# A change to a kernel

A Trainium2 kernel in Tile for eight cores. Each change is traced through the code before it is run; then its result is given, and at the end why.

## The inputs

From the reference program:

~~~python
D_MODEL = 2048
BATCH = 1
SEQ = 256
DEPTH = 2
N_MIXERS = 2
BLOCK = 128
NEG_INF = -1e30
RMS_EPS = 1e-6
FOX_HEAD_DIM = 64
FOX_HEADS = D_MODEL // FOX_HEAD_DIM
FOX_WIDTH = FOX_HEADS * FOX_HEAD_DIM
FOX_IN = 4 * FOX_WIDTH + FOX_HEADS
SWA_HEAD_DIM = 64
SWA_Q_HEADS = D_MODEL // SWA_HEAD_DIM
SWA_KV_HEADS = SWA_Q_HEADS // 8
SWA_GROUP = SWA_Q_HEADS // SWA_KV_HEADS
SWA_WINDOW = 128
SWA_WIDTH = SWA_Q_HEADS * SWA_HEAD_DIM
SWA_KV_WIDTH = SWA_KV_HEADS * SWA_HEAD_DIM
SWA_IN = 2 * SWA_WIDTH + 2 * SWA_KV_WIDTH
ROPE_THETA = 500000.0
ROT_DIM = SWA_HEAD_DIM // 4
N_FOX_LAYERS = (DEPTH + 1) // 2
N_SWA_LAYERS = DEPTH // 2
kernel_name = "fox_swa_sink_interleaved_gated_hybrid"
_drawn_inputs = setup_float32
def setup_float32(seed: int = 0) -> dict:
    key = jax.random.key(0)
    ks = jax.random.split(key, 10)
    x = jax.random.normal(ks[0], (BATCH, SEQ, D_MODEL), jnp.float32)
    norm_g = 1.0 + 0.02 * jax.random.normal(ks[1], (DEPTH, D_MODEL), jnp.float32)
    fox_w_in = jax.random.normal(ks[2], (N_FOX_LAYERS, D_MODEL, FOX_IN), jnp.float32) * D_MODEL ** -0.5
    fox_b_f = (jnp.linspace(1.0, 6.0, FOX_HEADS, dtype=jnp.float32)[None, :]
               + 0.1 * jax.random.normal(ks[3], (N_FOX_LAYERS, FOX_HEADS), jnp.float32))
    fox_w_out = jax.random.normal(ks[4], (N_FOX_LAYERS, FOX_WIDTH, D_MODEL), jnp.float32) * FOX_WIDTH ** -0.5
    swa_w_in = jax.random.normal(ks[5], (N_SWA_LAYERS, D_MODEL, SWA_IN), jnp.float32) * D_MODEL ** -0.5
    swa_sinks = 0.5 * jax.random.normal(ks[6], (N_SWA_LAYERS, SWA_Q_HEADS), jnp.float32)
    swa_w_out = jax.random.normal(ks[7], (N_SWA_LAYERS, SWA_WIDTH, D_MODEL), jnp.float32) * SWA_WIDTH ** -0.5
    final_g = 1.0 + 0.02 * jax.random.normal(ks[8], (D_MODEL,), jnp.float32)
    return {"x": x, "norm_g": norm_g, "fox_w_in": fox_w_in, "fox_b_f": fox_b_f,
            "fox_w_out": fox_w_out, "swa_w_in": swa_w_in, "swa_sinks": swa_sinks,
            "swa_w_out": swa_w_out, "final_g": final_g}
def setup_float32(seed=0):
    import zlib
    import numpy as np
    out = dict(_drawn_inputs(seed))
    spreads = {}
    factors = {'norm_g': 6.62, 'swa_sinks': 60.662, 'final_g': 8.166}
    for name, (base, spread) in spreads.items():
        noise = np.random.default_rng([zlib.crc32(name.encode()), seed]).standard_normal(out[name].shape)
        drawn = base * np.exp(spread * noise) if base else spread * noise
        out[name] = __import__('jax').numpy.asarray(drawn.astype(out[name].dtype))
    for name, factor in factors.items():
        out[name] = (out[name] * factor).astype(out[name].dtype)
    return out
def setup_inputs():
    return {k: jnp.asarray(v).astype(jnp.bfloat16) for k, v in setup_float32(0).items()}
~~~

## The kernel

This version passes the check below.

~~~python
import numpy as np
import ml_dtypes
from concourse import mybir, bass
import concourse.tile as tile
BF = mybir.dt.bfloat16
F16 = mybir.dt.float16
F32 = mybir.dt.float32
AF = mybir.ActivationFunctionType
ALU = mybir.AluOpType
AX = mybir.AxisListType
NEG = -1e30
EPS = 1e-6
ALL8 = ("core_a", "core_b", "hbm")
def input_shard_spec():
    return {
        "fox_w_out": (None, None, ALL8),
        "swa_w_out": (None, None, ALL8),
        "final_g": (ALL8,),
        "x": (None, None, ALL8),
        "norm_g": (None, ALL8),
        "fox_b_f": (None, ALL8),
        "swa_sinks": (None, ALL8),
    }
def _consts():
    p = np.arange(128)
    mask_c = np.where(p[None, :] <= p[:, None], 0.0, NEG)
    mask_w = np.where(p[None, :] > p[:, None], 0.0, NEG)
    sel = np.zeros((128, 4))
    for h in range(4):
        for base in (0, 64, 96):
            sel[base + h, h] = -1.0
    tri = (p[:, None] <= p[None, :]).astype(np.float32)
    cb = np.concatenate([mask_c, mask_w, tri, sel], 1).astype(ml_dtypes.bfloat16)
    inv = 500000.0 ** (-np.arange(8, dtype=np.float32) / 8)
    cos = np.zeros((128, 2, 16), np.float32)
    sin = np.zeros((128, 2, 16), np.float32)
    for b in range(2):
        ang = (p + 128 * b).astype(np.float32)[:, None] * inv[None, :].astype(np.float32)
        cos[:, b] = np.concatenate([np.cos(ang), np.cos(ang)], 1)
        sin[:, b] = np.concatenate([-np.sin(ang), np.sin(ang)], 1)
    cf = np.concatenate([cos.reshape(128, 32), sin.reshape(128, 32)], 1).astype(np.float32)
    unit = np.concatenate([np.ones((128, 32)), np.zeros((128, 32))], 1)
    return cb, cf, np.concatenate([cf, unit], 0).astype(np.float32)
def kernel(tc, ins, outs):
    nc = tc.nc
    x_d = ins["x"][0]
    wi1, wi2 = ins["fox_w_in"][0], ins["swa_w_in"][0]
    wo1_d, wo2_d = ins["fox_w_out"][0], ins["swa_w_out"][0]
    out_d = outs[0][0]
    pid = nc.partition_id()
    cb_np, cf_np, cu_np = _consts()
    cb_d = nc.inline_tensor(cb_np, name="cb_tab")
    cf_d = nc.inline_tensor(cf_np, name="cf_tab")
    cu_d = nc.inline_tensor(cu_np, name="cu_tab")
    id_d = nc.inline_tensor(np.eye(128).astype(ml_dtypes.bfloat16), name="id_tab")
    DVE, ACT, POOL, PE = nc.vector, nc.scalar, nc.gpsimd, nc.tensor
    SYNC = mybir.DependencyInfo(mybir.DependencyClass.Sync, mybir.DependencyReason.DATA)
    from contextlib import ExitStack
    with ExitStack() as es:
        P = es.enter_context(tc.sbuf_pool(name="sb", bufs=1))
        PS = es.enter_context(tc.psum_pool(name="ps", bufs=8))
        def sb(shape, dt, name):
            return P.tile(shape, dt, name=name)
        def ps(shape, dt, name):
            return PS.tile(shape, dt, name=name, tag="bank")
        SY, SC = nc.sync, nc.scalar
        es.enter_context(tc.manual_schedule(engines=None))
        x_o = sb([128, 2, 256], BF, "x_o")
        ident = sb([128, 128], BF, "ident")
        gc = sb([128, 4], BF, "gc")
        wfo = sb([128, 2, 32], BF, "wfo")
        bf_b = sb([128, 4], BF, "bf_b")
        cb = sb([128, 388], BF, "cb")
        cf, cu = sb([128, 64], F32, "cf"), sb([128, 64], F32, "cu")
        sk_b = sb([128, 4], BF, "sk_b")
        gf_b = sb([128, 256], BF, "gf_b")
        SY.dma_start(out=x_o[:], in_=x_d.rearrange("(b p) c -> p b c", p=128))
        SC.dma_start(out=ident[:], in_=id_d[:, :])
        SC.dma_start(out=gc[:, 0:2], in_=ins["norm_g"][0].rearrange("(m p) -> p m", p=128))
        SC.dma_start(out=wfo[:], in_=wi1[bass.ds(pid * 256, 256), 8192:8224].rearrange("(m p) c -> p m c", p=128))
        SC.dma_start(out=bf_b[:], in_=ins["fox_b_f"][0].partition_broadcast(128))
        SC.dma_start(out=gc[:, 2:4], in_=ins["norm_g"][1].rearrange("(m p) -> p m", p=128))
        SC.dma_start(out=sk_b[:], in_=ins["swa_sinks"][0].partition_broadcast(128))
        ACT.preload_act_table_set("natural_log_exp_and_others")
        wqk = sb([128, 2, 8, 2, 256], BF, "wqk")
        wv = sb([128, 2, 8, 256], BF, "wv")
        wg = sb([128, 2, 8, 256], BF, "wg")
        wo1 = sb([128, 2, 8, 256], BF, "wo1")
        w2 = sb([128, 2, 8, 320], BF, "w2")
        w2g = sb([128, 2, 8, 256], BF, "w2g")
        wo2 = sb([128, 2, 8, 256], BF, "wo2")
        def rows(w):
            return w.rearrange("(r m p) c -> p m r c", p=128, m=2)
        wq_v = rows(wi1[:, bass.ds(pid * 256, 256)])
        wk_v = rows(wi1[:, bass.ds(pid * 256 + 2048, 256)])
        wv_v = rows(wi1[:, bass.ds(pid * 256 + 4096, 256)])
        wg_v = rows(wi1[:, bass.ds(pid * 256 + 6144, 256)])
        kvh = pid // 2
        q2_v = rows(wi2[:, bass.ds(pid * 256, 256)])
        odd = pid % 2
        u2_v = rows(wi2[:, bass.ds(kvh * 64 + odd * 256 + 2048, 64)])
        g2_v = rows(wi2[:, bass.ds(pid * 256 + 2560, 256)])
        wo1_v, wo2_v = rows(wo1_d), rows(wo2_d)
        quarters = [(m, slice(4 * j, 4 * j + 4)) for m in range(2) for j in range(2)]
        queue = []
        def load(out, in_, behind=None):
            d = SY.dma_start(out=out, in_=in_)
            queue.append(d)
            if behind is None and len(queue) > 4:
                behind = queue[-5]
            if behind is not None:
                tc.add_manual_dep(d.ins, behind.ins.name, SYNC)
        m, s = quarters[0]
        load(wqk[:, m, s, 0, :], wq_v[:, m, s, :])
        load(wqk[:, m, s, 1, :], wk_v[:, m, s, :])
        wz = sb([128, 256], BF, "wz")
        DVE.memset(wz[:], 0.0)
        mask_c, mask_w, tri_b = (cb[:, i * 128:(i + 1) * 128] for i in range(3))
        cosA, sinA = sb([128, 2, 5, 16], F32, "cosA"), sb([128, 2, 5, 16], F32, "sinA")
        mask2 = mask_c.unsqueeze(1).to_broadcast([128, 2, 128])
        mc4 = sb([128, 4, 129], BF, "mc4")
        mw4 = sb([128, 4, 128], BF, "mw4")
        kP = sb([128, 4, 256], F16, "kP")
        vP = sb([128, 2, 4, 128], F16, "vP")
        CT = sb([128, 2, 128], BF, "CT")
        CB = sb([128, 256], BF, "CB")
        k2P = sb([128, 2, 256], F16, "k2P")
        v2P = [sb([128, 4, 64], F16, f"v2P{b}") for b in range(2)]
        mhalf = sb([128, 2], F32, "mhalf")
        ones_b = sb([128, 1], BF, "ones_b")
        ones_w = sb([128, 128], BF, "ones_w")
        ch = sb([128, 128], F16, "ch")
        cmul = sb([128, 2], F32, "cmul")
        cadd = sb([128, 2], F32, "cadd")
        DVE.memset(kP[:], 0.0)
        DVE.memset(vP[:], 0.0)
        DVE.memset(mhalf[:], -0.5)
        DVE.memset(ones_w[:], 1.0)
        DVE.memset(CT[:], 0.0)
        yall1 = [[sb([128, 8, 128], F16, f"yall1_{b}{m}") for m in range(2)] for b in range(2)]
        xall = [[sb([128, 8, 128], F16, f"xall_{b}{m}") for m in range(2)] for b in range(2)]
        yall2 = [[sb([128, 8, 128], F16, f"yall2_{b}{m}") for m in range(2)] for b in range(2)]
        pall = [sb([128, 8, 1], F32, f"pall_{b}") for b in range(2)]
        fall = [[sb([128, 8, 256], BF, "fall_0")], [sb([128, 8, 128], BF, f"fall_1{n}") for n in range(2)]]
        sall = [sb([128, 8, 1 + b], F32, f"sall_{b}") for b in range(2)]
        xT = [sb([128, 8, 256], F16, f"xT_{m}") for m in range(2)]
        fxa = sb([128, 8, 10], F32, "fxa")
        uall = [sb([128, 8, 64], F16, f"uall_{b}") for b in range(2)]
        dests = [*uall, *xT, fxa, *yall1[0], *yall1[1], *xall[0], *xall[1], *pall, *yall2[0], *yall2[1], *fall[0], *fall[1], *sall]
        cc = es.enter_context(tc.collective(replica_groups=[list(range(8))], shared_outs=[d[:] for d in dests], sems=len(dests)))
        sem_of = {id(d): cc.sems[i] for i, d in enumerate(dests)}
        def gather(dst, src, **pattern):
            s = sem_of[id(dst)]
            inc = cc.remote_dma_broadcast_einops(dst[:], src, remote_sem=s, **(pattern or {"repeat": "R p f -> S p R f"}))
            cc.wait_inc(s, inc, acquire=[dst[:]])
        def row_diags(r, n, name):
            hi, lo = sb([128, n], BF, name + "_hi"), sb([128, n], F32, name + "_lo")
            dg = sb([128, n, 2, 128], BF, name + "_dg")
            DVE.tensor_copy(hi[:], r)
            DVE.tensor_tensor(out=lo[:], in0=r, in1=hi[:], op=ALU.subtract)
            hf = sb([128, n], F32, name + "_hf")
            DVE.tensor_copy(hf[:], hi[:])
            for b in range(n):
                for i, c in enumerate((hf, lo)):
                    DVE.tensor_scalar(out=dg[:, b, i, :], in0=ident[:], scalar1=c[:, b:b + 1], scalar2=None, op0=ALU.mult)
            return dg
        def row_mm(dst, dg):
            n = dg.shape[1]
            for b in range(n):
                for i in range(2):
                    PE.matmul(dst[:, b * 128:(b + 1) * 128], lhsT=ones_w[:], rhs=dg[:, b, i, :], start=(b == 0 and i == 0), stop=(b == n - 1 and i == 1))
        warm_ps = ps([128, 256], F32, "warm_ps")
        def warm(n):
            for _ in range(n):
                PE.matmul(warm_ps[:], lhsT=wz[:, 0:128], rhs=wz[:], start=True, stop=True)
        POOL.memset(ones_b[:], 1.0)
        POOL.memset(cmul[:, 0:1], 1.0 / 2048)
        POOL.memset(cmul[:, 1:2], 64.0 / 2048)
        POOL.memset(cadd[:, 0:1], EPS)
        POOL.memset(cadd[:, 1:2], 64.0 * EPS)
        warm(10)
        gT = sb([128, 4], F32, "gT")
        DVE.tensor_copy(gT[:, 0:2], gc[:, 0:2])
        xTo = sb([128, 2, 256], F16, "xTo")
        for m in range(2):
            pt = ps([128, 256], BF, "xtp")
            for b in range(2):
                PE.transpose(pt[:, b * 128:(b + 1) * 128], x_o[:, b, m * 128:(m + 1) * 128], ident[:])
            x_done = DVE.tensor_scalar(out=xTo[:, m, :], in0=pt[:], scalar1=gT[:, m:m + 1], scalar2=None, op0=ALU.mult)
            if m == 0:
                gather(xT[m], xTo[:, m, :])
        warm(9)
        fps = ps([128, 2, 32], F32, "fps")
        for b in range(2):
            for m in range(2):
                PE.matmul(fps[:, b, :], lhsT=xTo[:, m, b * 128:(b + 1) * 128], rhs=wfo[:, m, :], start=m == 0, stop=m == 1)
        fmsg = sb([128, 8, 2, 5], F32, "fmsg")
        ssq = sb([128, 2], F32, "ssq")
        sqj = [sb([128, 256], F32, f"sqj{b}") for b in range(2)]
        ACT.activation(out=sqj[0][:], in_=x_o[:, 0, :], func=AF.Square, accum_out=ssq[:, 0:1])
        DVE.scalar_tensor_tensor(out=sqj[1][:], in0=x_o[:, 1, :], scalar=1.0, in1=x_o[:, 1, :], op0=ALU.mult, op1=ALU.mult, accum_out=ssq[:, 1:2])
        DVE.tensor_copy(fmsg[:, :, :, 4], ssq[:].unsqueeze(1).to_broadcast([128, 8, 2]))
        DVE.tensor_copy(fmsg[:, :, :, 0:4], fps[:].rearrange("p b (s h) -> p s b h", s=8))
        gather(fxa, fmsg[:].rearrange("p s b c -> p s (b c)"), rearrange="R P S F -> S P R F")
        gather(xT[1], xTo[:, 1, :])
        POOL.tensor_copy(ch[:], ident[:])
        m, s = quarters[1]
        load(wqk[:, m, s, 0, :], wq_v[:, m, s, :], x_done)
        load(wqk[:, m, s, 1, :], wk_v[:, m, s, :])
        for m, s in quarters[2:]:
            load(wqk[:, m, s, 0, :], wq_v[:, m, s, :])
            load(wqk[:, m, s, 1, :], wk_v[:, m, s, :])
        SY.dma_start(out=cb[:], in_=cb_d[:, :])
        for w_t, view in ((wv, wv_v), (wg, wg_v), (wo1, wo1_v)):
            for m, s in quarters:
                load(w_t[:, m, s, :], view[:, m, s, :])
        def load_w2(m, behind=None):
            for j in range(2):
                load(w2[:, m, 4 * j:4 * j + 4, 0:256], q2_v[:, m, 4 * j:4 * j + 4, :], behind)
            load(w2[:, m, :, 256:320], u2_v[:, m, :, :], behind)
        load_w2(0)
        SY.dma_start(out=cf[:], in_=cf_d[:, :])
        SY.dma_start(out=cu[:], in_=cu_d[bass.ds(odd * 128, 128), :])
        xg_done = []
        warm(4)
        qps = ps([128, 2, 256], F32, "qps")
        kps = ps([128, 2, 256], F32, "kps")
        def qk_proj(m, rs, between=None):
            for qk, dst in ((0, qps), (1, kps)):
                if qk == 1 and between is not None:
                    between()
                for r in rs:
                    for c in range(2):
                        PE.matmul(dst[:, c, :], lhsT=wqk[:, m, r, qk, c * 128:(c + 1) * 128], rhs=xT[m][:, r, :],
                                  start=(m == 0 and r == 0 and c == 0), stop=(m == 1 and r == 7 and c == 1))
        qk_proj(0, range(4))
        qk_proj(0, range(4, 8))
        fx = sb([128, 2, 5], F32, "fx")
        DVE.tensor_reduce(out=fx[:].rearrange("p b c -> p (b c)"), in_=fxa[:].rearrange("p r c -> p c r"), axis=AX.X, op=ALU.add)
        ms = sb([128, 2], F32, "ms")
        rstd = sb([128, 2], F32, "rstd")
        DVE.tensor_scalar(out=ms[:], in0=fx[:, :, 4], scalar1=1.0 / 2048, scalar2=EPS, op0=ALU.mult, op1=ALU.add)
        POOL.tensor_tensor(out=rstd[:], in0=ms[:], in1=mhalf[:], op=ALU.pow)
        POOL.tensor_copy(mc4[:, :, 0:128], mask_c.unsqueeze(1).to_broadcast([128, 4, 128]))
        POOL.tensor_copy(mc4[:, :, 128], sk_b[:])
        POOL.tensor_copy(mw4[:, :, 1:128], mask_w[:, 1:128].unsqueeze(1).to_broadcast([128, 4, 127]))
        POOL.tensor_copy(mw4[:, :, 0], sk_b[:])
        z = sb([128, 2, 4], F32, "z")
        for b in range(2):
            DVE.scalar_tensor_tensor(out=z[:, b, :], in0=fx[:, b, 0:4], scalar=rstd[:, b:b + 1], in1=bf_b[:], op0=ALU.mult, op1=ALU.add)
        az = sb([128, 2, 4], F32, "az")
        DVE.scalar_tensor_tensor(out=az[:], in0=z[:], scalar=-1.0, in1=z[:], op0=ALU.mult, op1=ALU.min)
        ez = sb([128, 2, 4], F32, "ez")
        ACT.activation(out=ez[:], in_=az[:], func=AF.Exp)
        lz = sb([128, 2, 4], F32, "lz")
        ACT.activation(out=lz[:], in_=ez[:], func=AF.Ln, bias=1.0)
        ACT.preload_act_table_set("exp_and_others")
        dg1 = row_diags(rstd[:], 2, "r1")
        qk_proj(1, range(4))
        rps = ps([128, 256], F32, "rps")
        row_mm(rps, dg1)
        LF = sb([128, 2, 3, 4], BF, "LF")
        lf, lr = sb([128, 2, 4], F32, "lf"), sb([128, 2, 4], F32, "lr")
        DVE.scalar_tensor_tensor(out=lf[:], in0=z[:], scalar=0.0, in1=lz[:], op0=ALU.min, op1=ALU.subtract)
        DVE.tensor_copy(LF[:, :, 0, :], lf[:])
        DVE.tensor_tensor(out=lr[:], in0=lf[:], in1=LF[:, :, 0, :], op=ALU.subtract)
        DVE.tensor_copy(LF[:, :, 1, :], lr[:])
        DVE.tensor_tensor(out=LF[:, :, 2, :], in0=lr[:], in1=LF[:, :, 1, :], op=ALU.subtract)
        rbc = sb([128, 256], F32, "rbc")
        ACT.activation(out=rbc[:], in_=rps[:], func=AF.Copy)
        lfb = [LF[:, b].rearrange("p i h -> p (i h)") for b in range(2)]
        cps = ps([128, 2, 12], F32, "cps")
        def sum_mm():
            PE.matmul(cps[:, 0, :], lhsT=tri_b, rhs=lfb[0], start=True, stop=False)
            PE.matmul(cps[:, 1, :], lhsT=ones_w[:], rhs=lfb[0], start=False, stop=False)
            PE.matmul(cps[:, 1, :], lhsT=tri_b, rhs=lfb[1], start=False, stop=True)
        qk_proj(1, range(4, 8), sum_mm)
        qT = sb([128, 2, 256], F16, "qT")
        def q_out(c):
            DVE.scalar_tensor_tensor(out=qT[:, c, :], in0=qps[:, c, :], scalar=0.125, in1=rbc[:], op0=ALU.mult, op1=ALU.mult)
        def k_out(c):
            for e in range(2):
                r = slice(e * 64, e * 64 + 64)
                DVE.tensor_tensor(out=kP[r, 2 * c + e, :], in0=kps[r, c, :], in1=rbc[r], op=ALU.mult)
        vps = [ps([128, 256], F32, f"vps{b}") for b in range(2)]
        def v_proj(m, rs):
            for r in rs:
                for b in range(2):
                    PE.matmul(vps[b][:], lhsT=xT[m][:, r, b * 128:(b + 1) * 128], rhs=wv[:, m, r, :],
                              start=(m == 0 and r == 0), stop=(m == 1 and r == 7))
        def v_out(b):
            src = vps[b][:].rearrange("p (r e d) -> p r e d", r=2, e=2)
            for e in range(2):
                ACT.activation(out=vP[:, b, e::2, e * 64:e * 64 + 64], in_=src[:, :, e, :], func=AF.Copy, scale=rstd[:, b:b + 1])
        class Gate:
            def __init__(self, name):
                self.h, self.t, self.g = (sb([128, 128], F32, name + n) for n in "htg")
            def mm(self, w, b, c, xs, between=None):
                self.gp = ps([128, 128], F32, "gp")
                for m in range(2):
                    if m == 1 and between is not None:
                        between()
                    for r in range(8):
                        PE.matmul(self.gp[:], lhsT=w[:, m, r, c * 128:(c + 1) * 128], rhs=xs(m, r), start=(m == 0 and r == 0), stop=(m == 1 and r == 7))
                return self
            def half(self, r_row):
                DVE.scalar_tensor_tensor(out=self.h[:], in0=self.gp[:], scalar=0.5, in1=r_row, op0=ALU.mult, op1=ALU.mult)
                ACT.activation(out=self.t[:], in_=self.h[:], func=AF.Tanh)
                return self
            def out(self, eng=DVE):
                if eng is DVE:
                    DVE.scalar_tensor_tensor(out=self.g[:], in0=self.t[:], scalar=1.0, in1=self.h[:], op0=ALU.add, op1=ALU.mult)
                else:
                    POOL.tensor_tensor(out=self.g[:], in0=self.t[:], in1=self.h[:], op=ALU.mult)
                    POOL.tensor_tensor(out=self.g[:], in0=self.g[:], in1=self.h[:], op=ALU.add)
        def gate1(b, c):
            return Gate(f"g1_{b}{c}").mm(wg, b, c, lambda m, r: xT[m][:, r, b * 128:(b + 1) * 128]).half(rbc[:, b * 128:(b + 1) * 128])
        class Pair:
            def __init__(self, b, c, lay):
                self.b, self.c, self.lay, self.h0 = b, c, lay, 2 * c
                self.name = f"a{lay}_{b}{c}"
                self.nk = 128 * (b + 1) + (1 if lay == 2 and b == 0 else 0)
                self.k0 = 1 if lay == 2 and b == 1 else 0
                self.n = 128 * (b + 1)
                self.e = sb([128, 2, self.nk], F16, self.name + "_e")
                self.p = sb([128, 2, self.n], F16, self.name + "_p") if lay == 2 else self.e
                self.ngm, self.sums, self.rc = (sb([128, 2], F32, self.name + n) for n in ("_ngm", "_sum", "_rc"))
                if self.k0:
                    POOL.memset(self.p[:, :, 0:1], 0.0)
            def mm(self):
                b, h0 = self.b, self.h0
                sp = self.sp = ps([128, 2, self.nk], F32, "sp")
                if self.lay == 1:
                    for i in range(2):
                        PE.matmul(sp[:, i, :], lhsT=cb[:, 384 + h0 + i:385 + h0 + i].to_broadcast([128, 128]), rhs=CB[:, 0:self.n], start=i == 0, stop=False)
                    PE.matmul(sp[:, :, b * 128:], lhsT=ident[:], rhs=mask2, start=False, stop=False)
                    for i in range(2):
                        PE.matmul(sp[:, i, :], lhsT=qT[:, self.c, b * 128:(b + 1) * 128], rhs=kP[:, h0 + i, 0:self.n], start=False, stop=i == 1)
                    return
                if b == 0:
                    PE.matmul(sp[:], lhsT=ident[:], rhs=mc4[:, h0:h0 + 2, :], start=True, stop=False)
                else:
                    PE.matmul(sp[:, :, 0:128], lhsT=ident[:], rhs=mw4[:, h0:h0 + 2, :], start=True, stop=False)
                    PE.matmul(sp[:, :, 128:256], lhsT=ident[:], rhs=mask2, start=False, stop=False)
                for i in range(2):
                    PE.matmul(sp[:, i, self.k0:self.n], lhsT=q2T[b][:, self.c, :], rhs=k2P[:, i, self.k0:self.n], start=False, stop=i == 1)
            def red(self):
                DVE.tensor_reduce(out=self.ngm[:], in_=self.sp[:], axis=AX.X, op=ALU.max, negate=True)
            def exp(self):
                for i in range(2):
                    ACT.activation(out=self.e[:, i, :], in_=self.sp[:, i, :], func=AF.Exp, bias=self.ngm[:, i:i + 1], accum_out=self.sums[:, i:i + 1])
            def norm(self):
                DVE.reciprocal(self.rc[:], self.sums[:])
                for i in range(2):
                    DVE.tensor_scalar(out=self.p[:, i, self.k0:self.n], in0=self.e[:, i, self.k0:self.n], scalar1=self.rc[:, i:i + 1], scalar2=None, op0=ALU.mult)
            def tr(self, on_act):
                nb = self.b + 1
                self.pT = sb([128, 2, nb, 128], F16, self.name + "_pT")
                tp = ps([128, 2, nb, 128], F16, "tp")
                for i in range(2):
                    for kb in range(nb):
                        PE.transpose(tp[:, i, kb, :], self.p[:, i, kb * 128:(kb + 1) * 128], ch[:])
                if on_act:
                    ACT.activation(out=self.pT[:], in_=tp[:], func=AF.Copy)
                else:
                    DVE.tensor_copy(self.pT[:], tp[:])
            def values(self):
                self.yp = ps([128, 128], F32, "yp")
                for i in range(2):
                    for kb in range(self.b + 1):
                        v = vP[:, kb, self.h0 + i, :] if self.lay == 1 else v2P[kb][:].rearrange("p (e a) d -> p e (a d)", e=2)[:, i, :]
                        PE.matmul(self.yp[:], lhsT=v, rhs=self.pT[:, i, kb, :], start=(i == 0 and kb == 0), stop=(i == 1 and kb == self.b))
            def send(self, gate, dst):
                ys = sb([128, 128], F16, self.name + "_ys")
                self.done = DVE.tensor_tensor(out=ys[:], in0=self.yp[:], in1=gate.g[:], op=ALU.mult)
                gather(dst[self.b][self.c], ys[:])
        v_proj(0, range(4))
        cs, rem = sb([128, 2, 4], F32, "cs"), sb([128, 2, 4], F32, "rem")
        q_out(0)
        DVE.tensor_reduce(out=cs[:], in_=cps[:].rearrange("p b (i h) -> p b h i", i=3), axis=AX.X, op=ALU.add)
        DVE.tensor_copy(CT[:, :, 0:4], cs[:])
        DVE.tensor_tensor(out=rem[:], in0=cs[:], in1=CT[:, :, 0:4], op=ALU.subtract)
        DVE.tensor_copy(CT[:, :, 64:68], rem[:])
        DVE.tensor_tensor(out=CT[:, :, 96:100], in0=rem[:], in1=CT[:, :, 64:68], op=ALU.subtract)
        k_out(0)
        q_out(1)
        k_out(1)
        cpt = ps([128, 256], BF, "cpt")
        for b in range(2):
            PE.transpose(cpt[:, b * 128:(b + 1) * 128], CT[:, b, :], ident[:])
        v_proj(0, range(4, 8))
        ACT.activation(out=CB[:], in_=cpt[:], func=AF.Copy)
        a00, a01, a10, a11 = a1 = [Pair(b, c, 1) for b in range(2) for c in range(2)]
        for a in a1:
            a.mm()
        a00.red(), a00.exp(), a01.red(), a01.exp()
        a10.red(), a10.exp()
        a00.norm()
        a11.red(), a11.exp()
        a01.norm()
        v_proj(1, range(8))
        a10.norm()
        a11.norm()
        v_out(0)
        g00 = gate1(0, 0)
        a00.tr(False)
        g00.out()
        a01.tr(False)
        v_out(1)
        g01 = gate1(0, 1)
        a00.values(), a00.send(g00, yall1)
        g01.out()
        a01.values(), a01.send(g01, yall1)
        load_w2(1, a01.done)
        for tab, i in ((cosA, 0), (sinA, 32)):
            POOL.tensor_copy(tab[:, :, 0:4, :], cf[:, i:i + 32].rearrange("p (b f) -> p b f", b=2).unsqueeze(2).to_broadcast([128, 2, 4, 16]))
            POOL.tensor_copy(tab[:, :, 4, :], cu[:, i:i + 32].rearrange("p (b f) -> p b f", b=2))
        a10.tr(False)
        g10 = gate1(1, 0)
        a11.tr(True)
        g10.out()
        a10.values(), a10.send(g10, yall1)
        g11 = gate1(1, 1)
        a11.values()
        g11.out()
        a11.send(g11, yall1)
        x1b = [[sb([128, 128], F16, f"x1b_{b}{c}") for c in range(2)] for b in range(2)]
        sq = [[sb([128, 128], BF, f"sq_{b}{c}") for c in range(2)] for b in range(2)]
        DVE.tensor_copy(gT[:, 2:4], gc[:, 2:4])
        def out1(b, c, between=None):
            op = ps([128, 128], F32, "op")
            PE.matmul(op[:], lhsT=x_o[:, b, c * 128:(c + 1) * 128], rhs=ident[:], start=True, stop=False)
            for m in range(2):
                if m == 1 and between is not None:
                    between()
                for r in range(8):
                    PE.matmul(op[:], lhsT=wo1[:, m, r, c * 128:(c + 1) * 128], rhs=yall1[b][m][:, r, :], start=False, stop=(m == 1 and r == 7))
            xg = sb([128, 128], F16, f"xg_{b}{c}")
            xg_done.append(DVE.tensor_scalar(out=xg[:], in0=op[:], scalar1=gT[:, 2 + c:3 + c], scalar2=None, op0=ALU.mult))
            ACT.activation(out=sq[b][c][:], in_=op[:], func=AF.Square)
            ACT.activation(out=x1b[b][c][:], in_=op[:], func=AF.Copy)
            gather(xall[b][c], xg[:])
        def part_sum(b):
            pp = ps([128, 1], F32, "pp")
            for c in range(2):
                PE.matmul(pp[:], lhsT=sq[b][c][:], rhs=ones_b[:], start=c == 0, stop=c == 1)
            part = sb([128, 1], F32, f"part_{b}")
            DVE.tensor_copy(part[:], pp[:])
            gather(pall[b], part[:])
        POOL.memset(k2P[:], 0.0)
        for b in range(2):
            POOL.memset(v2P[b][:], 0.0)
        out1(0, 0)
        out1(0, 1)
        out1(1, 0, lambda: part_sum(0))
        out1(1, 1)
        for i, (m, s) in enumerate(quarters):
            load(w2g[:, m, s, :], g2_v[:, m, s, :], xg_done[3] if i < 2 else None)
        q2T, rb2, qks, kk = [None, None], [None, None], [None, None], [None, None]
        def rstd_pow(tot, name):
            ms_, r2 = sb([128, 2], F32, name + "_m"), sb([128, 2], F32, name)
            DVE.scalar_tensor_tensor(out=ms_[:], in0=cmul[:], scalar=tot, in1=cadd[:], op0=ALU.mult, op1=ALU.add)
            POOL.tensor_tensor(out=r2[:], in0=ms_[:], in1=mhalf[:], op=ALU.pow)
            return r2
        def rstd2(b):
            ss = sb([128, 1], F32, f"ss2_{b}")
            DVE.tensor_reduce(out=ss[:], in_=pall[b][:, :, 0], axis=AX.X, op=ALU.add)
            return rstd_pow(ss[:], f"r2_{b}")
        qps2, kvps2 = [None, None], [None, None]
        def qkv2(b, m, between=None):
            if m == 0:
                qps2[b], kvps2[b] = ps([128, 256], F32, "qp"), ps([128, 64], F32, "kvp")
            for r in range(8):
                if r == 5 and between is not None:
                    between()
                for dst, w in ((qps2[b], w2[:, m, r, 0:256]), (kvps2[b], w2[:, m, r, 256:320])):
                    PE.matmul(dst[:], lhsT=xall[b][m][:, r, :], rhs=w, start=(m == 0 and r == 0), stop=(m == 1 and r == 7))
        def rope_u(b, r2):
            kvp = kvps2[b]
            qk = sb([128, 5, 64], F16, f"qk_{b}")
            DVE.tensor_scalar(out=qk[:, 4, :], in0=kvp[:], scalar1=r2[:, 0:1], scalar2=None, op0=ALU.mult)
            ra, rr = sb([128, 5, 16], F32, f"ra_{b}"), sb([128, 5, 16], F32, f"rr_{b}")
            done = rope(DVE, b, slice(4, 5), qk, ra, rr)
            gather(uall[b], qk[:, 4, :])
            qks[b] = qk, ra, rr
            return done
        def rope(eng, b, hs, qk, ra, rr):
            eng.tensor_tensor(out=ra[:, hs], in0=qk[:, hs, 0:16], in1=cosA[:, b, hs], op=ALU.mult)
            eng.tensor_tensor(out=rr[:, hs, 0:8], in0=qk[:, hs, 8:16], in1=sinA[:, b, hs, 0:8], op=ALU.mult)
            eng.tensor_tensor(out=rr[:, hs, 8:16], in0=qk[:, hs, 0:8], in1=sinA[:, b, hs, 8:16], op=ALU.mult)
            return eng.tensor_tensor(out=qk[:, hs, 0:16], in0=ra[:, hs], in1=rr[:, hs], op=ALU.add)
        def rope_q(b, r2):
            qk, ra, rr = qks[b]
            ACT.activation(out=qk[:, 0:4, :], in_=qps2[b][:].rearrange("p (h d) -> p h d", h=4), func=AF.Copy, scale=r2[:, 1:2])
            rope(POOL, b, slice(0, 4), qk, ra, rr)
        def kv_in(b):
            kk[b] = sb([128, 2, 64], F16, f"kk_{b}")
            DVE.tensor_copy(kk[b][:], uall[b][:, bass.ds(kvh * 2, 1), :].to_broadcast([128, 2, 64]))
            POOL.tensor_copy(v2P[b][:, 0::3, :], uall[b][:, bass.ds(kvh * 2 + 1, 1), :].to_broadcast([128, 2, 64]))
        def row2(b, dg):
            rp2 = ps([128, 128], F32, "rp2")
            row_mm(rp2, dg)
            rb2[b] = sb([128, 128], F32, f"rb2_{b}")
            ACT.activation(out=rb2[b][:], in_=rp2[:], func=AF.Copy)
        def qk_transpose(b):
            ktp, qtp = ps([128, 128], F16, "ktp"), ps([128, 2, 128], F16, "qtp")
            for m in range(2):
                PE.transpose(qtp[:, m, :], qks[b][0][:, 2 * m:2 * m + 2, :].rearrange("p h d -> p (h d)"), ch[:])
            PE.transpose(ktp[:], kk[b][:].rearrange("p h d -> p (h d)"), ch[:])
            q2 = sb([128, 2, 128], F16, f"q2T_{b}")
            ACT.activation(out=q2[:], in_=qtp[:], func=AF.Copy)
            for e in range(2):
                DVE.tensor_copy(k2P[e * 64:e * 64 + 64, e, b * 128:(b + 1) * 128], ktp[e * 64:e * 64 + 64, :])
            q2T[b] = q2
        def gate2(b, c, between=None):
            return Gate(f"g2_{b}{c}").mm(w2g, b, c, lambda m, r: xall[b][m][:, r, :], between)
        def out2(b, c0, cols, fs):
            fp = ps([128, 128 * len(cols)], F32, "fp")
            for i, c in enumerate(cols):
                PE.matmul(fp[:, i * 128:(i + 1) * 128], lhsT=x1b[b][c][:], rhs=ch[:], start=i == 0, stop=False)
            n = 128 * len(cols)
            for m in range(2):
                for r in range(8):
                    PE.matmul(fp[:], lhsT=yall2[b][m][:, r, :], rhs=wo2[:, m, r, c0:c0 + n], start=False, stop=(m == 1 and r == 7))
            fm, fj = sb([128, n], BF, f"fm_{b}{c0}"), sb([128, n], BF, f"fj_{b}{c0}")
            DVE.tensor_tensor(out=fm[:], in0=fp[:], in1=gf_b[:, c0:c0 + n], op=ALU.mult)
            ACT.activation(out=fj[:], in_=fp[:], func=AF.Square, accum_out=fs)
            return fm
        def finish(b):
            ss, sj, ln, rf = (sb([128, n], F32, f"{nm}_{b}") for nm, n in (("ssf", 1), ("sj", 8 * (b + 1)), ("lnf", 1), ("rf", 1)))
            ACT.activation(out=sj[:], in_=sall[b][:].rearrange("p r c -> p (r c)"), func=AF.Copy, accum_out=ss[:])
            ACT.activation(out=ln[:], in_=ss[:], func=AF.Ln, scale=1.0 / 2048, bias=cadd[:, 0:1])
            ACT.activation(out=rf[:], in_=ln[:], func=AF.Exp, scale=-0.5)
            return rf
        def store(b, rf):
            n = 256 // len(fall[b])
            for eng, q, r0, nr in ((DVE, SY, 0, 2), (ACT, SC if b else SY, 6, 2), (DVE, SY, 2, 2), (DVE, SY, 4, 2)):
                o = sb([128, nr, 256], BF, f"o_{b}_{r0}")
                for i, src in enumerate(fall[b]):
                    dst, s_ = o[:, :, i * n:(i + 1) * n], src[:, r0:r0 + nr, :]
                    if eng is DVE:
                        DVE.tensor_scalar(out=dst, in0=s_, scalar1=rf[:, 0:1], scalar2=None, op0=ALU.mult)
                    else:
                        ACT.activation(out=dst, in_=s_, func=AF.Copy, scale=rf[:, 0:1])
                q.dma_start(out=out_d[b * 128:(b + 1) * 128, r0 * 256:(r0 + nr) * 256], in_=o[:].rearrange("p r c -> p (r c)"))
        b00, b01, b10, b11 = [Pair(b, c, 2) for b in range(2) for c in range(2)]
        r20 = rstd2(0)
        qkv2(0, 0, lambda: part_sum(1))
        dg20 = row_diags(r20[:, 0:1], 1, "r20")
        qkv2(0, 1)
        rope_u(0, r20)
        r21 = rstd2(1)
        rope_q(0, r20)
        qkv2(1, 0)
        row2(0, dg20)
        dg21 = row_diags(r21[:, 0:1], 1, "r21")
        qkv2(1, 1)
        kv_in(0)
        u_done = rope_u(1, r21)
        load(gf_b[:], ins["final_g"][:].partition_broadcast(128), u_done)
        for i, (m, s) in enumerate(quarters):
            load(wo2[:, m, s, :], wo2_v[:, m, s, :], u_done if i < 3 else None)
        rope_q(1, r21)
        qk_transpose(0)
        row2(1, dg21)
        g20 = gate2(0, 0)
        b00.mm(), b01.mm()
        b00.red(), b00.exp(), b01.red(), b01.exp()
        kv_in(1)
        g20.half(rb2[0][:])
        g20.out(POOL)
        g21 = gate2(0, 1)
        b00.norm()
        qk_transpose(1)
        b01.norm()
        def scores_1():
            b10.mm(), b11.mm()
            g21.half(rb2[0][:])
            g21.out(POOL)
            b10.red(), b10.exp(), b11.red(), b11.exp()
        g30 = gate2(1, 0, scores_1)
        b00.tr(False)
        b01.tr(False)
        g30.half(rb2[1][:])
        g31 = gate2(1, 1)
        b10.norm()
        b00.values()
        b01.values()
        b11.norm()
        b00.send(g20, yall2)
        b01.send(g21, yall2)
        b10.tr(True)
        g31.half(rb2[1][:])
        g30.out()
        b11.tr(False)
        g31.out()
        ACT.preload_act_table_set("natural_log_exp_and_others")
        fs0, fs1 = sb([128, 1], F32, "fs_0"), sb([128, 2], F32, "fs_1")
        b10.values(), b10.send(g30, yall2)
        b11.values(), b11.send(g31, yall2)
        fm0 = out2(0, 0, (0, 1), fs0[:])
        gather(fall[0][0], fm0[:])
        gather(sall[0], fs0[:])
        fma = out2(1, 0, (0,), fs1[:, 0:1])
        gather(fall[1][0], fma[:])
        fmb = out2(1, 128, (1,), fs1[:, 1:2])
        gather(fall[1][1], fmb[:])
        gather(sall[1], fs1[:])
        rf0 = finish(0)
        store(0, rf0)
        rf1 = finish(1)
        store(1, rf1)
~~~

## The check

Each version is built for the chip and then run in the instruction-level simulator with its race detector on. The run must end, and the outputs must be finite and agree with the reference within bounds. A version can fail by a data race, a semaphore race, a deadlock, NaN or inf, wrong values, a read of memory that it has not written, or a refusal by the build. The simulator fills memory that was never written with NaN and refuses most reads of bytes that still belong to an earlier tile. Tile gives a tile its slot at its first write; tiles of one tag take their slots in the order in which the code first writes them, while other ready work may be reordered; a deadlock over slots is found when the kernel is built.

## Change 1, to the kernel above

~~~diff
--- before.py
+++ after.py
@@ -79,8 +79,6 @@
         SC.dma_start(out=gc[:, 0:2], in_=ins["norm_g"][0].rearrange("(m p) -> p m", p=128))
         SC.dma_start(out=wfo[:], in_=wi1[bass.ds(pid * 256, 256), 8192:8224].rearrange("(m p) c -> p m c", p=128))
         SC.dma_start(out=bf_b[:], in_=ins["fox_b_f"][0].partition_broadcast(128))
-        SC.dma_start(out=gc[:, 2:4], in_=ins["norm_g"][1].rearrange("(m p) -> p m", p=128))
-        SC.dma_start(out=sk_b[:], in_=ins["swa_sinks"][0].partition_broadcast(128))
         ACT.preload_act_table_set("natural_log_exp_and_others")
         wqk = sb([128, 2, 8, 2, 256], BF, "wqk")
         wv = sb([128, 2, 8, 256], BF, "wv")
@@ -141,18 +139,20 @@
         xall = [[sb([128, 8, 128], F16, f"xall_{b}{m}") for m in range(2)] for b in range(2)]
         yall2 = [[sb([128, 8, 128], F16, f"yall2_{b}{m}") for m in range(2)] for b in range(2)]
         pall = [sb([128, 8, 1], F32, f"pall_{b}") for b in range(2)]
-        fall = [[sb([128, 8, 256], BF, "fall_0")], [sb([128, 8, 128], BF, f"fall_1{n}") for n in range(2)]]
-        sall = [sb([128, 8, 1 + b], F32, f"sall_{b}") for b in range(2)]
+        fall = [sb([128, 8, 2, 128], BF, f"fall_{b}") for b in range(2)]
+        sall = [sb([128, 8, 2], F32, f"sall_{b}") for b in range(2)]
         xT = [sb([128, 8, 256], F16, f"xT_{m}") for m in range(2)]
         fxa = sb([128, 8, 10], F32, "fxa")
         uall = [sb([128, 8, 64], F16, f"uall_{b}") for b in range(2)]
-        dests = [*uall, *xT, fxa, *yall1[0], *yall1[1], *xall[0], *xall[1], *pall, *yall2[0], *yall2[1], *fall[0], *fall[1], *sall]
-        cc = es.enter_context(tc.collective(replica_groups=[list(range(8))], shared_outs=[d[:] for d in dests], sems=len(dests)))
-        sem_of = {id(d): cc.sems[i] for i, d in enumerate(dests)}
+        dests = [*uall, *xT, fxa, *yall1[0], *yall1[1], *xall[0], *xall[1], *pall, *yall2[0], *yall2[1], *sall]
+        halves = [fall[b][:, :, n, :] for b in range(2) for n in range(2)]
+        cc = es.enter_context(tc.collective(replica_groups=[list(range(8))], shared_outs=[d[:] for d in dests] + [d[:] for d in fall], sems=len(dests) + 4))
+        sem_of = {id(d): cc.sems[i] for i, d in enumerate(dests + halves)}
         def gather(dst, src, **pattern):
             s = sem_of[id(dst)]
-            inc = cc.remote_dma_broadcast_einops(dst[:], src, remote_sem=s, **(pattern or {"repeat": "R p f -> S p R f"}))
-            cc.wait_inc(s, inc, acquire=[dst[:]])
+            ap = dst if any(dst is h for h in halves) else dst[:]
+            inc = cc.remote_dma_broadcast_einops(ap, src, remote_sem=s, **(pattern or {"repeat": "R p f -> S p R f"}))
+            cc.wait_inc(s, inc, acquire=[ap])
         def row_diags(r, n, name):
             hi, lo = sb([128, n], BF, name + "_hi"), sb([128, n], F32, name + "_lo")
             dg = sb([128, n, 2, 128], BF, name + "_dg")
@@ -197,8 +197,8 @@
         fmsg = sb([128, 8, 2, 5], F32, "fmsg")
         ssq = sb([128, 2], F32, "ssq")
         sqj = [sb([128, 256], F32, f"sqj{b}") for b in range(2)]
-        ACT.activation(out=sqj[0][:], in_=x_o[:, 0, :], func=AF.Square, accum_out=ssq[:, 0:1])
-        DVE.scalar_tensor_tensor(out=sqj[1][:], in0=x_o[:, 1, :], scalar=1.0, in1=x_o[:, 1, :], op0=ALU.mult, op1=ALU.mult, accum_out=ssq[:, 1:2])
+        for b in range(2):
+            DVE.scalar_tensor_tensor(out=sqj[b][:], in0=x_o[:, b, :], scalar=1.0, in1=x_o[:, b, :], op0=ALU.mult, op1=ALU.mult, accum_out=ssq[:, b:b + 1])
         DVE.tensor_copy(fmsg[:, :, :, 4], ssq[:].unsqueeze(1).to_broadcast([128, 8, 2]))
         DVE.tensor_copy(fmsg[:, :, :, 0:4], fps[:].rearrange("p b (s h) -> p s b h", s=8))
         gather(fxa, fmsg[:].rearrange("p s b c -> p s (b c)"), rearrange="R P S F -> S P R F")
@@ -241,10 +241,6 @@
         rstd = sb([128, 2], F32, "rstd")
         DVE.tensor_scalar(out=ms[:], in0=fx[:, :, 4], scalar1=1.0 / 2048, scalar2=EPS, op0=ALU.mult, op1=ALU.add)
         POOL.tensor_tensor(out=rstd[:], in0=ms[:], in1=mhalf[:], op=ALU.pow)
-        POOL.tensor_copy(mc4[:, :, 0:128], mask_c.unsqueeze(1).to_broadcast([128, 4, 128]))
-        POOL.tensor_copy(mc4[:, :, 128], sk_b[:])
-        POOL.tensor_copy(mw4[:, :, 1:128], mask_w[:, 1:128].unsqueeze(1).to_broadcast([128, 4, 127]))
-        POOL.tensor_copy(mw4[:, :, 0], sk_b[:])
         z = sb([128, 2, 4], F32, "z")
         for b in range(2):
             DVE.scalar_tensor_tensor(out=z[:, b, :], in0=fx[:, b, 0:4], scalar=rstd[:, b:b + 1], in1=bf_b[:], op0=ALU.mult, op1=ALU.add)
@@ -254,7 +250,13 @@
         ACT.activation(out=ez[:], in_=az[:], func=AF.Exp)
         lz = sb([128, 2, 4], F32, "lz")
         ACT.activation(out=lz[:], in_=ez[:], func=AF.Ln, bias=1.0)
+        SC.dma_start(out=gc[:, 2:4], in_=ins["norm_g"][1].rearrange("(m p) -> p m", p=128))
+        SC.dma_start(out=sk_b[:], in_=ins["swa_sinks"][0].partition_broadcast(128))
         ACT.preload_act_table_set("exp_and_others")
+        POOL.tensor_copy(mc4[:, :, 0:128], mask_c.unsqueeze(1).to_broadcast([128, 4, 128]))
+        POOL.tensor_copy(mc4[:, :, 128], sk_b[:])
+        POOL.tensor_copy(mw4[:, :, 1:128], mask_w[:, 1:128].unsqueeze(1).to_broadcast([128, 4, 127]))
+        POOL.tensor_copy(mw4[:, :, 0], sk_b[:])
         dg1 = row_diags(rstd[:], 2, "r1")
         qk_proj(1, range(4))
         rps = ps([128, 256], F32, "rps")
@@ -303,10 +305,13 @@
                     for r in range(8):
                         PE.matmul(self.gp[:], lhsT=w[:, m, r, c * 128:(c + 1) * 128], rhs=xs(m, r), start=(m == 0 and r == 0), stop=(m == 1 and r == 7))
                 return self
-            def half(self, r_row):
+            def half(self, r_row, tanh=True):
                 DVE.scalar_tensor_tensor(out=self.h[:], in0=self.gp[:], scalar=0.5, in1=r_row, op0=ALU.mult, op1=ALU.mult)
+                if tanh:
+                    self.tanh()
+                return self
+            def tanh(self):
                 ACT.activation(out=self.t[:], in_=self.h[:], func=AF.Tanh)
-                return self
             def out(self, eng=DVE):
                 if eng is DVE:
                     DVE.scalar_tensor_tensor(out=self.g[:], in0=self.t[:], scalar=1.0, in1=self.h[:], op0=ALU.add, op1=ALU.mult)
@@ -514,42 +519,37 @@
             q2T[b] = q2
         def gate2(b, c, between=None):
             return Gate(f"g2_{b}{c}").mm(w2g, b, c, lambda m, r: xall[b][m][:, r, :], between)
-        def out2(b, c0, cols, fs):
-            fp = ps([128, 128 * len(cols)], F32, "fp")
-            for i, c in enumerate(cols):
-                PE.matmul(fp[:, i * 128:(i + 1) * 128], lhsT=x1b[b][c][:], rhs=ch[:], start=i == 0, stop=False)
-            n = 128 * len(cols)
+        def out2(b, n, fs):
+            fp = ps([128, 128], F32, "fp")
+            PE.matmul(fp[:], lhsT=x1b[b][n][:], rhs=ch[:], start=True, stop=False)
             for m in range(2):
                 for r in range(8):
-                    PE.matmul(fp[:], lhsT=yall2[b][m][:, r, :], rhs=wo2[:, m, r, c0:c0 + n], start=False, stop=(m == 1 and r == 7))
-            fm, fj = sb([128, n], BF, f"fm_{b}{c0}"), sb([128, n], BF, f"fj_{b}{c0}")
-            DVE.tensor_tensor(out=fm[:], in0=fp[:], in1=gf_b[:, c0:c0 + n], op=ALU.mult)
-            ACT.activation(out=fj[:], in_=fp[:], func=AF.Square, accum_out=fs)
-            return fm
+                    PE.matmul(fp[:], lhsT=yall2[b][m][:, r, :], rhs=wo2[:, m, r, n * 128:(n + 1) * 128], start=False, stop=(m == 1 and r == 7))
+            fm, fj = sb([128, 128], BF, f"fm_{b}{n}"), sb([128, 128], BF, f"fj_{b}{n}")
+            DVE.tensor_tensor(out=fm[:], in0=fp[:], in1=gf_b[:, n * 128:(n + 1) * 128], op=ALU.mult)
+            ACT.activation(out=fj[:], in_=fp[:], func=AF.Square, accum_out=fs[:, n:n + 1])
+            gather(halves[2 * b + n], fm[:])
         def finish(b):
-            ss, sj, ln, rf = (sb([128, n], F32, f"{nm}_{b}") for nm, n in (("ssf", 1), ("sj", 8 * (b + 1)), ("lnf", 1), ("rf", 1)))
+            ss, sj, ln, rf = (sb([128, n], F32, f"{nm}_{b}") for nm, n in (("ssf", 1), ("sj", 16), ("lnf", 1), ("rf", 1)))
             ACT.activation(out=sj[:], in_=sall[b][:].rearrange("p r c -> p (r c)"), func=AF.Copy, accum_out=ss[:])
             ACT.activation(out=ln[:], in_=ss[:], func=AF.Ln, scale=1.0 / 2048, bias=cadd[:, 0:1])
             ACT.activation(out=rf[:], in_=ln[:], func=AF.Exp, scale=-0.5)
             return rf
-        def store(b, rf):
-            n = 256 // len(fall[b])
-            for eng, q, r0, nr in ((DVE, SY, 0, 2), (ACT, SC if b else SY, 6, 2), (DVE, SY, 2, 2), (DVE, SY, 4, 2)):
-                o = sb([128, nr, 256], BF, f"o_{b}_{r0}")
-                for i, src in enumerate(fall[b]):
-                    dst, s_ = o[:, :, i * n:(i + 1) * n], src[:, r0:r0 + nr, :]
-                    if eng is DVE:
-                        DVE.tensor_scalar(out=dst, in0=s_, scalar1=rf[:, 0:1], scalar2=None, op0=ALU.mult)
-                    else:
-                        ACT.activation(out=dst, in_=s_, func=AF.Copy, scale=rf[:, 0:1])
-                q.dma_start(out=out_d[b * 128:(b + 1) * 128, r0 * 256:(r0 + nr) * 256], in_=o[:].rearrange("p r c -> p (r c)"))
+        def store(b, rf, eng, q, r0):
+            o = sb([128, 2, 256], BF, f"o_{b}_{r0}")
+            src = fall[b][:, r0:r0 + 2].rearrange("p r n c -> p r (n c)")
+            if eng is DVE:
+                DVE.tensor_scalar(out=o[:], in0=src, scalar1=rf[:, 0:1], scalar2=None, op0=ALU.mult)
+            else:
+                ACT.activation(out=o[:], in_=src, func=AF.Copy, scale=rf[:, 0:1])
+            q.dma_start(out=out_d[b * 128:(b + 1) * 128, r0 * 256:(r0 + 2) * 256], in_=o[:].rearrange("p r c -> p (r c)"))
         b00, b01, b10, b11 = [Pair(b, c, 2) for b in range(2) for c in range(2)]
         r20 = rstd2(0)
         qkv2(0, 0, lambda: part_sum(1))
         dg20 = row_diags(r20[:, 0:1], 1, "r20")
         qkv2(0, 1)
+        r21 = rstd2(1)
         rope_u(0, r20)
-        r21 = rstd2(1)
         rope_q(0, r20)
         qkv2(1, 0)
         row2(0, dg20)
@@ -565,48 +565,51 @@
         row2(1, dg21)
         g20 = gate2(0, 0)
         b00.mm(), b01.mm()
-        b00.red(), b00.exp(), b01.red(), b01.exp()
+        b00.red(), b00.exp(), b01.red()
         kv_in(1)
-        g20.half(rb2[0][:])
-        g20.out(POOL)
+        g20.half(rb2[0][:], False)
         g21 = gate2(0, 1)
+        qk_transpose(1)
+        b01.exp()
+        g20.tanh(), g20.out(POOL)
         b00.norm()
-        qk_transpose(1)
-        b01.norm()
         def scores_1():
             b10.mm(), b11.mm()
+            b10.red()
+            b01.norm()
             g21.half(rb2[0][:])
             g21.out(POOL)
-            b10.red(), b10.exp(), b11.red(), b11.exp()
+            b11.red(), b10.exp(), b11.exp()
         g30 = gate2(1, 0, scores_1)
         b00.tr(False)
         b01.tr(False)
-        g30.half(rb2[1][:])
         g31 = gate2(1, 1)
         b10.norm()
-        b00.values()
-        b01.values()
+        g30.half(rb2[1][:])
         b11.norm()
-        b00.send(g20, yall2)
-        b01.send(g21, yall2)
+        b00.values(), b00.send(g20, yall2)
+        b01.values(), b01.send(g21, yall2)
         b10.tr(True)
         g31.half(rb2[1][:])
         g30.out()
         b11.tr(False)
         g31.out()
         ACT.preload_act_table_set("natural_log_exp_and_others")
-        fs0, fs1 = sb([128, 1], F32, "fs_0"), sb([128, 2], F32, "fs_1")
+        fs0, fs1 = sb([128, 2], F32, "fs_0"), sb([128, 2], F32, "fs_1")
         b10.values(), b10.send(g30, yall2)
         b11.values(), b11.send(g31, yall2)
-        fm0 = out2(0, 0, (0, 1), fs0[:])
-        gather(fall[0][0], fm0[:])
+        out2(0, 0, fs0)
+        out2(0, 1, fs0)
         gather(sall[0], fs0[:])
-        fma = out2(1, 0, (0,), fs1[:, 0:1])
-        gather(fall[1][0], fma[:])
-        fmb = out2(1, 128, (1,), fs1[:, 1:2])
-        gather(fall[1][1], fmb[:])
+        out2(1, 0, fs1)
+        rf0 = finish(0)
+        store(0, rf0, DVE, SY, 0)
+        out2(1, 1, fs1)
         gather(sall[1], fs1[:])
-        rf0 = finish(0)
-        store(0, rf0)
+        for r0 in (2, 4, 6):
+            store(0, rf0, DVE, SY, r0)
         rf1 = finish(1)
-        store(1, rf1)
+        store(1, rf1, DVE, SY, 0)
+        store(1, rf1, ACT, SC, 6)
+        store(1, rf1, DVE, SY, 2)
+        store(1, rf1, DVE, SY, 4)
~~~

### Trace

1. The diff, in order.
 - The `SC.dma_start` loads of `gc[:, 2:4]` and `sk_b` leave the head.
 - `fall` becomes two tiles [128, 8, 2, 128]; `sall[0]` grows to [128, 8, 2]. `halves` holds four sub-views. There are `len(dests) + 4` semaphores, and `gather` picks `ap`.
 - `sqj[0]`/`ssq[:, 0:1]` move from ACT to DVE.
 - The `mc4`/`mw4` POOL copies move below the two relocated loads.
 - `Gate.half` gains a flag and `tanh` is split out.
 - `out2` makes one 128-column tile per call and sends it; `finish` uses a 16-wide `sj`; `store` writes one piece per call.
 - `rstd2(1)` moves above `rope_u(0, r20)`.
 - The layer-2 attention and tail are reordered. PSUM tag "bank" is concerned (`sp`, `gp`, `qtp`, `ktp`, `tp`, `yp`, `fp`).

2. Moved loads: who writes `gc[:, 2:4]` and `sk_b` before the first read? `gc[:, 0:2]` is still loaded at the head and read by `DVE.tensor_copy(gT[:, 0:2], gc[:, 0:2])`. Columns 2:4 are first read by `DVE.tensor_copy(gT[:, 2:4], gc[:, 2:4])`, after the four layer-1 sends. `sk_b` is first read by `POOL.tensor_copy(mc4[:, :, 128], sk_b[:])`, which now stands after the load, so Tile records a read-after-write edge. `mc4` and `mw4` are read only by layer-2 `mm`. On ACT the loads follow the `Ln`, and POOL's `pow` for `rstd` precedes the copies, so nothing the loads need waits on POOL. Every byte has its writer in time.

3. `ssq`: b=0 writes column 0 and b=1 column 1, both on DVE, both fp32 `accum_out`, with `x_o` in SBUF for both inputs. The copy into `fmsg[:, :, :, 4]` follows on DVE. The Trainium skill warns that DVE issue order alone does not make a same-engine read-after-write safe; no `tile_critical` encloses these lines, so Tile supplies that wait.

4. Semaphores of the collective. `dests` now counts 2+2+1+4+4+2+4+2 = 21, and four halves make 25; it was 24. `dests + halves` has 25 entries, so index 20 is `sall[1]`, and 21 to 24 are the halves. Lookup is by `id(dst)`: `out2` passes `halves[2 * b + n]`, the same living objects, so b=0,n=0 takes semaphore 21 and b=1,n=1 takes 24. Each semaphore serves one gather, so two broadcasts never share a count.

5. Can the halves collide? Half n on source core R covers `fall[b][:, R, n, :]`: 128 bf16 = 256 bytes at offset (2R+n)·256 in each partition. For R=0: 0 and 256; R=3: 1536 and 1792; R=7: 3584 and 3840, ending at 4096. They are disjoint. The source `fm` is [128, 128], matching the view [128, 8, 128] under `R p f -> S p R f`. Both whole tiles are in `shared_outs`, and the last dim is contiguous. Should the dependency tracker treat the interleaved views as overlapping, the second broadcast merely waits for the first, which every core has already issued.

6. `store` reads `fall[b][:, r0:r0 + 2]`, shape [128, 2, 2, 128], merged to [128, 2, 256]. Both halves have been acquired in code order: for b=0 before `finish(0)`, for b=1 before the last four stores. r0 = 0, 2, 4, 6 occurs once for each b, so all 2048 columns are written once. Column order within core r is n·128+c, matching `gf_b` and `wo2` slicing. Names `o_{b}_{r0}` are distinct.

7. `sall`: `fs[:, n:n + 1]` is written for n=0 and n=1 before `gather(sall[b], fs[:])`. `sj` is [128, 16] against 8·2 inputs. The sum covers all 2048 columns, as before. No unwritten element is read.

8. Cross-core hang in the tail? `finish(0)` on ACT and `store(0, rf0, DVE, SY, 0)` on DVE stand before `out2(1, 1, fs1)`. They wait for all cores' `halves[0]`, `halves[1]` and `sall[0]`. Each core sends these from instructions earlier than its own wait, so no core's contribution depends on a later one. The same argument holds for `rstd2(1)`: `part_sum(1)` is traced inside `qkv2(0, 0)`, with its DVE copy and gather ahead of the moved reduction on every core.

9. PSUM banks, eight of them, first writes in order: qp0, kvp0, pp1, qp1, kvp1, rp2_0, qtp0, ktp0, rp2_1, gp20, sp00, sp01, gp21, qtp1, ktp1, gp30, sp10, sp11, tp00, tp01, gp31, yp00, yp01, tp10, tp11, yp10, yp11, then four fp. The delayed reader is `b01.exp()`, now behind ACT's copy of qtp1. qtp1 comes two after sp01, so a bank is free for it once rp2_0 (eight back), read by `row2(0)`, and the tiles before rp2_0 are released. tp01 is eight after sp01, and comes after the exp. gp21 is read in `scores_1` after `b10.red()`, which needs sp10; eight back from sp10 is rp2_1, read by an earlier ACT copy. Eight after gp21 is gp31, later. gp30 is read after `b10.norm()`, and tp10, eight after it, comes after that half. Eight back from sp11 is gp20, read by `g20.half(rb2[0][:], False)`. Last trip: eight back from fp of (1,1) is yp01, whose send precedes it on DVE. No bank waits on a reader behind its new user.

10. Engine order in the attention. ACT: b00.exp, qtp1 copy, b01.exp, g20 tanh, g21 tanh, b10.exp, b11.exp. DVE: b00.red, b01.red, `kk[1]`, g20.half, ktp1 copies, b00.norm, b10.red, b01.norm, g21.half, b11.red. b01.norm needs b01.exp, which needs the qtp1 transposes on PE; those need only `qks[1]` from POOL's rope and `ch`. POOL's g20.out waits for g20's tanh, which waits on nothing of POOL after it. The chain is acyclic. `k2P` columns 128:256 are written after b00/b01 `mm`, which read 0:128.

11. Values of the split gate: `g20.tanh(), g20.out(POOL)` runs tanh before `t` is read; every other `half` keeps the default and still returns `self`, so `gate1` works. All tanh calls precede the final table preload; the later Square, Copy, Ln and Exp are the same functions as before. b01's `p` is normalised before `b01.tr`, and `ngm` precedes each exp.

12. Operands: the new DVE store reads bf16 SBUF; `fp` is 512 bytes per partition, inside one bank, started by the identity product and stopped at m=1, r=7. GpSimd gets no PSUM operand. Space growth is a few dozen bytes.

13. Nothing found leads to a failure. The riskiest new access is the strided broadcast into `fall[b][:, :, n, :]`, closed by one semaphore per half and `cc.wait_inc(s, inc, acquire=[ap])` before the stores. The forecast is a pass, with some doubt left over the builder's treatment of a sub-view as a remote destination.

Verdict before the run: it passes the check (chance of passing: 85 in 100).

### Result

The version passed the check.

## Why change 1 passed

A near version read memory that it had not written, or went out of bounds:

~~~text
concourse.bass_interp.WorkerFailure: Worker process crashed during simulation: 1 (exit code 1), 2 (exit code 1), 5 (exit code 1), 7 (exit code 1)
Worker 1 raised RuntimeError: Attempt to read data for sbuf tensor sk_b_117 (id: 14) accessed memory that's uninitialized
(The other workers' errors are in this exception's `raised`, and on stderr.)
~~~

From that version to this one:

~~~diff
--- before.py
+++ after.py
@@ -242,8 +242,4 @@
         DVE.tensor_scalar(out=ms[:], in0=fx[:, :, 4], scalar1=1.0 / 2048, scalar2=EPS, op0=ALU.mult, op1=ALU.add)
         POOL.tensor_tensor(out=rstd[:], in0=ms[:], in1=mhalf[:], op=ALU.pow)
-        POOL.tensor_copy(mc4[:, :, 0:128], mask_c.unsqueeze(1).to_broadcast([128, 4, 128]))
-        POOL.tensor_copy(mc4[:, :, 128], sk_b[:])
-        POOL.tensor_copy(mw4[:, :, 1:128], mask_w[:, 1:128].unsqueeze(1).to_broadcast([128, 4, 127]))
-        POOL.tensor_copy(mw4[:, :, 0], sk_b[:])
         z = sb([128, 2, 4], F32, "z")
         for b in range(2):
@@ -258,4 +254,8 @@
         SC.dma_start(out=sk_b[:], in_=ins["swa_sinks"][0].partition_broadcast(128))
         ACT.preload_act_table_set("exp_and_others")
+        POOL.tensor_copy(mc4[:, :, 0:128], mask_c.unsqueeze(1).to_broadcast([128, 4, 128]))
+        POOL.tensor_copy(mc4[:, :, 128], sk_b[:])
+        POOL.tensor_copy(mw4[:, :, 1:128], mask_w[:, 1:128].unsqueeze(1).to_broadcast([128, 4, 127]))
+        POOL.tensor_copy(mw4[:, :, 0], sk_b[:])
         dg1 = row_diags(rstd[:], 2, "r1")
         qk_proj(1, range(4))
~~~

The place most easily broken is the first read of `sk_b`. Its load, `SC.dma_start(out=sk_b[:], ...)`, moved from the head to after the `Ln` activation. Its readers are `POOL.tensor_copy(mc4[:, :, 128], sk_b[:])` and `POOL.tensor_copy(mw4[:, :, 0], sk_b[:])`. In this version both stand below the load, so the write is traced first and Tile orders the reads after it.

The near version moved the load but left the copies above it, next to the `rstd` `pow`. Traced that way, the read has no earlier writer; at most the later DMA is ordered after the read. Its message names exactly that buffer: "sbuf tensor sk_b_117 ... accessed memory that's uninitialized". The message does not print the reading instruction; likely it is the `mc4` copy, the first of the two. The only difference between the two versions is the place of the four POOL copies.

In the kernel before the change, the copies had the higher position too, but the load of `sk_b` stood at the head and protected them.

The deciding rule is that the writer must precede the reader in program order. It follows from the code with Tile's dependency tracking, and the message confirms it. The other moved load, `gc[:, 2:4]`, is read only by the later `DVE.tensor_copy(gT[:, 2:4], gc[:, 2:4])`.

On a chip. No chip run of this version is shown, and a pass in the simulator leaves that open.

The trace in hindsight. The forecast was right. Step 2 decided it: it named the moved load, found the first read of `sk_b` and placed it after the load. Its ranking in step 13 put the strided broadcast higher, though the near run failed at `sk_b`.

Step 10 is false in "need only `qks[1]` from POOL's rope and `ch`": POOL's rope rewrites 16 of each head's 64 columns, ACT's scaled copy supplies the other 48, and the transpose also needs a free bank, as in step 9. The chain stays acyclic. Step 2 is false in "nothing the loads need waits on POOL": on ACT the loads stand behind the `Ln`, whose input comes through `z` from POOL's `pow` for `rstd`. What holds is that they need none of the four POOL copies below them.

The recounts hold: 21 plus 4 semaphores and offsets up to 4096. Step 5's remark on overlapping views was a guess; the pass settles step 13's doubt about sub-views as remote destinations in the simulator.

To carry over. When a load is moved later in a Tile kernel, find every reader of its buffer and check that each still stands below the load in program order, on whatever engine it runs.
